# A change to a kernel

A Trainium2 kernel in raw Bass. Each change is traced through the code before it is run; then its result is given, and at the end why.

## The inputs

From the reference program:

~~~python
D_MODEL = 1024
BATCH = 1
SEQ = 1024
DEPTH = 1
DEC_BATCH = 8
DEC_SEQ = 1
PAST_LEN = 1024
PAGE_SIZE = 128
HEAD_DIM = 64
NSA_HEADS = 8
CMP_BLOCK = 32
SEL_BLOCK = 64
TOP_N = 16
WINDOW = 512
DIFF_HEADS = 4
DIFF_KV_HEADS = 2
DIFF_GROUP = DIFF_HEADS // DIFF_KV_HEADS
DIFF_VDIM = 2 * HEAD_DIM
NSA_WIDTH = NSA_HEADS * HEAD_DIM
DIFF_WIDTH = DIFF_HEADS * DIFF_VDIM
D_FF = ((8 * D_MODEL + 3 * 256 - 1) // (3 * 256)) * 256
Q_BLOCK = 128
CACHE_SIZES = (HEAD_DIM, HEAD_DIM, HEAD_DIM, HEAD_DIM, DIFF_KV_HEADS * 2 * HEAD_DIM, DIFF_KV_HEADS * DIFF_VDIM)
CACHE_W = sum(CACHE_SIZES)
WIN_W = 2 * HEAD_DIM
IN_SIZES = (NSA_WIDTH, CACHE_W, WIN_W, 3 * NSA_HEADS, DIFF_HEADS * 2 * HEAD_DIM, 2 * D_MODEL)
IN_W = sum(IN_SIZES)
FORCE_SCORE = 1e9
NEG_INF = -1e30
EPS = 1e-6
kernel_name = 'nsa_diffattn_gated_merge_step'
~~~

The reference program's inputs, by name, type and shape:

~~~text
x_prompt: float32 [1, 1024, 1024]
x_sample: float32 [8, 1, 1024]
cache_kv: float32 [1, 80, 128, 768]
state_win_kv: float32 [1, 8, 512, 128]
page_table: int32 [8, 8]
c_prompt: float32 [1, 1024]
c_sample: float32 [8, 1024]
w_ada: float32 [1, 1024, 6144]
b_ada: float32 [1, 6144]
norm1_g: float32 [1, 1024]
norm2_g: float32 [1, 1024]
w_in: float32 [1, 1024, 3992]
nsa_q_norm: float32 [1, 64]
nsa_k_norm: float32 [1, 3, 64]
nsa_cmp_wk: float32 [1, 32]
nsa_cmp_wv: float32 [1, 32]
nsa_cmp_pe: float32 [1, 32, 64]
diff_q_norm: float32 [1, 64]
diff_k_norm: float32 [1, 64]
diff_lambda: float32 [1, 4, 64]
diff_subln: float32 [1, 128]
w_br_nsa: float32 [1, 512, 1024]
w_br_diff: float32 [1, 512, 1024]
w_out: float32 [1, 1024, 1024]
w_ffn_in: float32 [1, 1024, 5632]
w_ffn_out: float32 [1, 2816, 1024]
~~~

## The kernel

This version passes the check below. Parts that the changes do not touch are left out, as marked.

~~~python
from contextlib import ExitStack
import numpy as np
from collections import namedtuple
import concourse.bass as bass
from concourse import mybir
F32 = mybir.dt.float32
F32R = mybir.dt.float32r
I32 = mybir.dt.int32
ALU = mybir.AluOpType
ACT = mybir.ActivationFunctionType
AX = mybir.AxisListType
ds = bass.ds
P = 128
D = 1024
KD = D // P
SEQ = 1024
TT = SEQ // P
# ... lines 18 to 27 left out
D_FF = 2816
# ... lines 29 to 37 left out
MC = 2 * D
TCH = NTOK // 3
assert ZCH * NZCH == ZW and TCH * 3 == NTOK
class Scope:
# ... lines 42 to 48 left out
            for x in Scope.cleared:
                self.nc.release_semaphore(x)
            for x in self.sems:
                self.nc.gpsimd.sem_clear(x)
            Scope.cleared = self.sems
        return self.stack.__exit__(*a)
    def sb(self, name, shape, dt=F32, side=None):
        return self.stack.enter_context(self.nc.sbuf_tensor(f"{self.tag}_{name}", shape, dt, side=side or self.side))
    def ps(self, name, shape, dt=F32):
        return self.stack.enter_context(self.nc.psum_tensor(f"{self.tag}_{name}", shape, dt))
    def sem(self, name):
        self.sems.append(self.nc.alloc_semaphore(f"{self.tag}_{name}"))
        return self.sems[-1]
    def pool_sem(self, name):
        return self.nc.alloc_semaphore(f"{self.tag}_{name}")
def f32(ap):
    return ap.bitcast(F32)
def modulation_and_h(nc, io, g):
    WC = 256
    NMOD = 6 * D // WC
    ZC = ZW // 8
# ... lines 70 to 76 stand in the diff
        whi = [s.sb(f"whi{i}", [P, KD, WC], F32R) for i in range(SPLITS)]
        wlo = [s.sb(f"wlo{i}", [P, KD, WC], F32R) for i in range(SPLITS)]
        c9 = s.sb("c9", [NC9, D])
        c18 = s.sb("c18", [P, KD, 2 * NC9], F32R)
        pick = s.sb("pick", [2 * NC9, NC9])
        mod = [s.sb(f"mod{i}", [2 * NC9, WC]) for i in range(2)]
        x = s.sb("x", [P, TT, D])
        xs = c9[0:NDEC, :]
        ssq = s.sb("ssq", [P, TT + 1])
        rstd = s.sb("rstd", [P, TT + 1])
        rows64 = s.sb("rows64", [64, P])
        biasT = s.sb("biasT", [P, 6 * KD])
        hf = s.sb("hf", [P, 3, 512])
        junk = hf[:].rearrange("p a b -> p (a b)")[:, 0:D]
        aT = s.sb("aT", [P, KD, NC9])
        hs = s.sb("hs", [P, KD, NDEC])
        pc = s.ps("pc", [P, KD, NC9])
        pm = [s.ps(f"pm{i}", [2 * NC9, WC]) for i in range(3)]
        pt = [s.ps(f"pt{i}", [P, 512]) for i in range(3)]
        pq = s.ps("pq", [P, 2, NC9])
        c_in, rows_in, w_in = s.sem("c_in"), s.sem("rows_in"), [s.sem(f"w_in{i}") for i in range(RAWS)]
        x_in, xs_in = [s.pool_sem(f"x_in{t}") for t in range(TT)], s.pool_sem("xs_in")
# ... lines 99 to 104 left out
        w_all = io["w_in"][0].rearrange("(k p) n -> p k n", p=P)
# ... lines 106 to 108 left out
        with nc.Block() as block:
            @block.sync
            def _(sp):
# ... lines 112 to 116 left out
                for p, (kind, n) in enumerate(SEQUENCE):
                    if p >= RAWS:
                        old, k = SEQUENCE[p - RAWS]
# ... lines 120 to 123 left out
                    if kind == "w":
                        sp.dma_start(wr[p % RAWS][:], w_ada[:, :, n * WC:(n + 1) * WC]).then_inc(w_in[p % RAWS], 16)
                    else:
                        sp.dma_start(wr[p % RAWS][:, :, 0:ZC], w_all[:, :, n * ZC:(n + 1) * ZC]).then_inc(w_in[p % RAWS], 16)
                load_constants(sp, io, g)
                sp.dma_start(g.graw0[:], w_all[:, :, C_M:C_M + P]).then_inc(g.graw_in, 16)
            def loaded(engine, m):
                engine.wait_ge(w_in[m % RAWS], m // RAWS * 16 + 16)
            @block.gpsimd
            def _(pool):
                pool.wait_ge(w_in[1], 16)
# ... lines 135 to 139 left out
            def _(act):
# ... lines 141 to 159 left out
                for p, (kind, n) in enumerate(SEQUENCE):
                    if kind == "w":
# ... lines 162 to 164 left out
                        act.activation(whi[n % SPLITS][:], wr[p % RAWS][:], ACT.Copy).then_inc(w_hi, 1)
# ... lines 166 to 174 left out
            def _(pe):
# ... lines 176 to 185 left out
                def mod_transposed(m):
                    pe.wait_ge(pm_read, place["w", m] + 1)
                    if m:
                        pe.wait_ge(modT_sb, m)
                    for q in range(2):
                        mm = pe.matmul(pq[:, q, :], mod[m % 2][:, q * P:(q + 1) * P], pick[:], start=True, stop=True)
                    mm.then_inc(modT_ps, 1)
# ... lines 193 to 200 left out
                        mm.then_inc(h_ps, 1)
                for p, (kind, n) in enumerate(SEQUENCE):
                    if p >= 3:
                        pe.wait_ge(pm_read, p - 2)
                    if kind == "w":
                        pe.wait_ge(w_lo, n + 1)
                        for k in range(KD):
                            for q, b in enumerate((whi, wlo)):
                                mm = pe.matmul(pm[p % 3][:], c18[:, k, :], b[n % SPLITS][:, k, :], start=(k == 0 and q == 0), stop=(k == KD - 1 and q == 1))
                    else:
                        loaded(pe, p)
                        pe.wait_ge(coef, 3)
                        for k in range(KD):
                            mm = pe.matmul(pm[p % 3][0:NDEC, 0:ZC], hs[:, k, :], wr[p % RAWS][:, k, 0:ZC], start=(k == 0), stop=(k == KD - 1))
                    mm.then_inc(pm_full, 1)
                    if p and SEQUENCE[p - 1][0] == "w":
                        mod_transposed(SEQUENCE[p - 1][1])
                    if p == UNIT0 - 1:
                        pe.wait_ge(xn_done, 1)
                        for k in range(KD):
# ... lines 221 to 227 stand in the diff
                dve.wait_ge(g.const_ready, 2)
                dve.tensor_tensor(pick[:], g.ident[0:2 * NC9, 0:NC9], g.ident[0:2 * NC9, NC9:2 * NC9], ALU.add).then_inc(picked, 1)
                dve.wait_ge(cT_ps, 1)
                dve.tensor_copy(c18[:, :, 0:NC9], pc[:]).then_inc(cT_done, 1)
                dve.wait_ge(cT_done, 1)
                dve.tensor_tensor(c18[:, :, NC9:2 * NC9], pc[:], f32(c18[:, :, 0:NC9]), ALU.subtract).then_inc(cT_done, 1)
                dve.wait_ge(r_ps, 1)
                dve.tensor_copy(g.gT[:], pt[0][:, 0:16]).then_inc(r_done, 1)
                dve.tensor_copy(biasT[:], pt[0][:, 16:64]).then_inc(r_done, 1)
                dve.wait_ge(r_done, 2)
                def read(p):
                    kind, n = SEQUENCE[p]
                    dve.wait_ge(pm_full, p + 1)
                    if kind == "w":
                        if n >= 2:
                            dve.wait_ge(modT_ps, n - 1)
                        dve.tensor_copy(mod[n % 2][:], pm[p % 3][:]).then_inc(pm_read, 1)
                    else:
                        dve.tensor_copy(g.zd[:, n * ZC:(n + 1) * ZC], pm[p % 3][0:NDEC, 0:ZC]).then_inc(pm_read, 1)
                def mod_biased(m):
                    dve.wait_ge(modT_ps, m + 1)
                    dve.tensor_tensor(g.modT[:, 2 * m:2 * m + 2, :], pq[:], biasT[:, 2 * m:2 * m + 2].unsqueeze(2).broadcast_to([P, 2, NC9]),
                                      ALU.add).then_inc(modT_sb, 1)
# ... lines 251 to 270 left out
                for p, (kind, n) in enumerate(SEQUENCE):
                    if kind == "w":
                        dve.wait_ge(w_hi, n + 1)
                        dve.tensor_tensor(wlo[n % SPLITS][:], wr[p % RAWS][:], f32(whi[n % SPLITS][:]), ALU.subtract).then_inc(w_lo, 1)
                    if p >= 1:
                        read(p - 1)
                    if p >= 2 and SEQUENCE[p - 2][0] == "w":
                        mod_biased(SEQUENCE[p - 2][1])
                    if p == RATE + 1:
                        dve.wait_ge(modT_sb, RATE)
                        dve.scalar_tensor_tensor(out=aT[:], in0=g.modT[:, KD:2 * KD, :], scalar=1.0,
                                                 in1=g.gT[:, 0:KD].unsqueeze(2).broadcast_to([P, KD, NC9]), op0=ALU.add, op1=ALU.mult).then_inc(coef, 1)
                        dve.wait_ge(sq_done, TT + 1)
                        dve.tensor_scalar(rstd[:], ssq[:], 1.0 / D, EPS, ALU.mult, ALU.add).then_inc(rstd_done, 1)
                        dve.wait_ge(std_done, 1)
                        dve.reciprocal(rstd[:], rstd[:]).then_inc(rstd_done, 1)
                        dve.wait_ge(rstd_done, 2)
                        dve.tensor_scalar(xs, xs, rstd[0:NDEC, TT:TT + 1], None, ALU.mult).then_inc(xn_done, 1)
                    if RATE + 1 <= p <= RATE + 4:
                        for t in range(2 * (p - RATE - 1), 2 * (p - RATE)):
                            normalised(t)
                    high_h(unit_at(p, 3))
# ... lines 293 to 300 stand in the diff
    NM6 = ZW // ZCH
    ORDER = Z_ORDER
    g.tsel = a.sb("tsel", [P, SEQ])
    g.twin = a.sb("twin", [P, WINDOW + P])
    g.tcmp = a.sb("tcmp", [P, TT * 32])
    g.seen = a.sb("seen", [P, TT * 32])
    g.rs = a.sb("rs", [P, TT, NG])
    rs = g.rs
    with Scope(nc, "z") as s:
        raw, hi0, lo0 = g.zraw[:], g.zhi[:], g.zlo[:]
        whi = [hi0, s.sb("whi1", [P, KD, ZCH], F32R)[:]]
        wlo = [lo0, s.sb("wlo1", [P, KD, ZCH], F32R)[:]]
        sq = [s.sb(f"sq{i}", [P, 8 * HD]) for i in range(2)]
        iot = s.sb("iot", [P, SEQ], I32)
        acc = g.z_banks + [s.ps(f"acc{i}", [P, 512]) for i in range(2)]
        w_in, raw_free, w_hi, w_lo = s.sem("w_in"), s.sem("raw_free"), s.sem("w_hi"), s.sem("w_lo")
        acc_full, z_done = s.sem("acc_full"), s.sem("z_done")
        sqd, ssd, means, roots, chain, rs_q, gat = (s.sem(x) for x in ("sqd", "ssd", "means", "roots", "chain", "rs_q", "gat"))
        iota, tabs, keeps, qp = s.sem("iota"), s.sem("tabs"), s.sem("keeps"), s.sem("qp")
        w = io["w_in"][0].rearrange("(k p) n -> p k n", p=P)
        closing = {1: ((C_QD, 8, 14),), 3: ((C_QN, NH, 0),), 5: ((C_SK, 1, 8), (C_DK, 4, 9), (C_WK, 1, 13))}
        units = [(n, t) for n in range(NM6) for t in range(TT)]
        turns = {u: i for i, u in enumerate((n, t) for n, t in units if n in closing)}
        with nc.Block() as block:
            @block.sync
            def _(sp):
                for n, c in enumerate(ORDER):
                    if n >= 2:
                        sp.wait_ge(raw_free, n - 1)
                        sp.dma_start(raw, w[:, :, c * ZCH:(c + 1) * ZCH]).then_inc(w_in, 16)
# ... lines 331 to 366 left out
            def _(act):
                for u, (n, t) in enumerate(units):
                    c = ORDER[n]
                    act.wait_ge(acc_full, u + 1)
                    act.activation(g.z[:, t, c * ZCH:(c + 1) * ZCH], acc[u % 6][:, 0:ZCH], ACT.Copy).then_inc(z_done, 1)
# ... lines 372 to 387 left out
            def _(dve):
# ... lines 389 to 393 left out
                def split(n):
                    j = n % 2
                    if n >= 2:
                        dve.wait_ge(w_in, n * 16 - 16)
# ... lines 398 to 459 left out
def prepare_keys(nc, io, g, a):
# ... lines 461 to 465 left out
    with Scope(nc, "keys") as s:
# ... lines 467 to 479 left out
        with nc.Block() as block:
            @block.scalar
            def _(act):
# ... lines 483 to 486 left out
                for i in range(6):
                    own = upper[i % 2]
                    act.wait_ge(kt, i // 2 + 1)
                    act.activation(g.kk[i][own, :], pk[i // 2 % 2][own, :], ACT.Copy).then_inc(khi, 1)
# ... lines 491 to 599 left out
def attention(nc, io, g):
    items, jobs = attention_stream()
    NU = 2 * TT
# ... lines 603 to 621 left out
    start, earlier, at_bank, holder = [], [], 0, [None] * BANKS
# ... lines 623 to 633 left out
    with Scope(nc, "nsa") as s:
# ... lines 635 to 673 left out
        with nc.Block() as block:
# ... lines 675 to 813 left out
            def _(act):
                def evacuate(t):
# ... lines 816 to 819 left out
                    act.activation(probT[t % 2][:, 0:n, :].rearrange("p a b -> p (a b)"), tp[0][:, 0:n * P],
                                   ACT.Copy).then_inc(tp_act, 1)
                def finish_two(t):
# ... lines 823 to 825 left out
                    act.activation(g.z[:, i, j * 2 * HD + C_QD:(j + 1) * 2 * HD + C_QD], o, ACT.Copy, scale=share2[:, i, 0:1]).then_inc(d_step, 1)
# ... lines 827 to 839 left out
                for n, (kind, x) in enumerate(items):
                    if kind == "queries":
                        h, half = x
                        act.wait_ge(q_ps, 2 * h + half + 1)
                        act.activation(qhi[h % 2][:, half * HALF:(half + 1) * HALF], sc[:, start[n]:start[n] + HALF], ACT.Copy).then_inc(q_hi, 1)
                    if kind == "two queries":
                        y, half = x
                        act.wait_ge(q2_ps, 2 * y + half + 1)
                        act.activation(q2hi[y % 2][:, half * HALF:(half + 1) * HALF], sc[:, start[n]:start[n] + HALF], ACT.Copy).then_inc(q2_hi, 1)
# ... lines 849 to 873 left out
            def _(dve):
# ... lines 875 to 887 left out
                def shares_of_two(t):
                    jb = jobs[t]
                    f, i, at, gate = jb.at // 4, jobs[t].tile, jb.at % NU - 3, jb.head * 3 + 1
# ... lines 891 to 897 left out
                    dve.tensor_tensor(r, r, g.G[:, low:high + 1:high - low, gate:gate + 2], ALU.mult).then_inc(shares, 1)
# ... lines 899 to 1029 left out
def tail(nc, io, g):
    KB = NH * HD // P
    NU = 4 * KB + 1
    NF = D_FF // P
    NO = 3 * KD
    LASTP = SEQ - 2 * TCH
    with Scope(nc, "tail") as s:
        pair = lambda a: a.rearrange("p (i k n) -> p i k n", i=2, n=P)
        raw, whi, wlo = pair(g.br_raw[:]), pair(g.br_hi[:]), pair(g.br_lo[:])
        raw, whi, wlo = ([a[:, i] for i in range(2)] for a in (raw, whi, wlo))
        gate = [a[:].rearrange("p (b t) -> p b t", b=2) for a in g.gates]
        flat = lambda a: a.rearrange("p k t -> p (k t)")
        chunk = [g.wo0[:]] + [g.wo14[:, i * 2048:(i + 1) * 2048] for i in range(4)] + [g.wo57[:, i * 2048:(i + 1) * 2048] for i in range(3)]
        wo_hi = [a[:, 0:1024].rearrange("p (k n) -> p k n", k=KD) for a in chunk]
        wo_lo = [a[:, 1024:2048].rearrange("p (k n) -> p k n", k=KD) for a in chunk]
        wo_raw = [g.raw1[:, i * KD:(i + 1) * KD, :] for i in range(2)]
        x2T = g.x2T[:]
        slots = [g.x_slots[:, i * D:(i + 1) * D] for i in range(4)] + [g.gates[1][:, i * D:(i + 1) * D] for i in range(2)]
        xt = [slots[t] if t < 6 else slots[t - 6] for t in range(TT)]
        xst = slots[2][0:NDEC, :]
        temp = [g.gates[0][:, i * TCH:(i + 1) * TCH] for i in range(6)]
        sq, part, rstd, t_n = temp[0:2], temp[2:4], temp[4], [temp[5], g.t1[:]]
        raw_u = [g.gates[1][:, 0:2 * D].rearrange("p (k n) -> p k n", k=2 * KD), g.raw1[:]]
        uhi = [g.uhi0[:], chunk[0].rearrange("p (k n) -> p k n", k=2 * KD)]
        ulo = [g.ulo0[:], chunk[1].rearrange("p (k n) -> p k n", k=2 * KD)]
        raw_o = [g.raw_o[:, i * D:(i + 1) * D] for i in range(2)]
        ohi, olo = [chunk[3 + i][:, 0:D] for i in range(2)], [chunk[3 + i][:, D:2 * D] for i in range(2)]
        a_hi = [g.wo57[:, 2 * i * NTOK:(2 * i + 1) * NTOK] for i in range(2)]
# ... lines 1058 to 1064 stand in the diff
        b_br = [bank[:, i, :] for i in range(6)]
        b_turn = [bank[:, i, :] for i in range(2, 8)]
        b_out = [bank[:, i, :] for i in (6, 7, 0, 1)]
        b_x = [bank[:, i, :] for i in (2, 3)]
# ... lines 1069 to 1075 stand in the diff
        wo_in, wo_hi_done, wo_split = [s.sem(f"wo_in{i}") for i in range(2)], s.sem("wo_hi_done"), s.sem("wo_split")
        x_in = [s.pool_sem(f"tail_x_in{t}") for t in range(TT + 1)]
        xT_ps, xT_sb, out_full, comb, d8_done = (s.sem(x) for x in ("xT_ps", "xT_sb", "out_full", "comb", "d8_done"))
        sq_done, added, ss_ps, mean, root, rs = (s.sem(x) for x in ("sq_done", "added", "ss_ps", "mean", "root", "rs"))
        t_done, h_hi_done, h_ready, hs_st, coef = (s.sem(x) for x in ("t_done", "h_hi_done", "h_ready", "hs_st", "coef"))
        u_in, o_in = [s.sem(f"u_in{i}") for i in range(2)], [s.sem(f"o_in{i}") for i in range(2)]
        raw_u_free, raw_o_free, u_hi_done, u_ready, o_hi_done, o_ready = (
            s.sem(x) for x in ("raw_u_free", "raw_o_free", "u_hi_done", "u_ready", "o_hi_done", "o_ready"))
        gate_full, val_full, silu_done, a_done, a_hi_done, a_ready = (
            s.sem(x) for x in ("gate_full", "val_full", "silu_done", "a_done", "a_hi_done", "a_ready"))
        o_full, o_read, tot0, fin_s, y_ps = (s.sem(x) for x in ("o_full", "o_read", "tot0", "fin_s", "y_ps"))
        y_sb, y_out = [s.sem(f"y_sb{i}") for i in range(2)], [s.sem(f"y_out{i}") for i in range(4)]
        w_a = io["w_br_nsa"][0].rearrange("(k p) n -> p k n", p=P)
        w_b = io["w_br_diff"][0].rearrange("(k p) n -> p k n", p=P)
        w_out = io["w_out"][0].rearrange("(k p) n -> p k n", p=P)
        gate_v = io["gate_d"].rearrange("(b r) t -> r b t", b=2)
        x_v = io["x_prompt"][0].rearrange("(t p) d -> p t d", p=P)
        w_u = io["w_ffn_in"][0].rearrange("(k p) n -> p k n", p=P)
        w_o = io["w_ffn_out"][0]
        y_v = io["y_p"][0].rearrange("(t p) d -> p t d", p=P)
        cols = [C_QN + k * P for k in range(KB)] + [C_QD + k * P for k in range(KB)]
        tok = lambda c: slice(c * TCH, (c + 1) * TCH)
        rows = lambda t: P if t < TT else NDEC
        part_w = lambda c: TCH if c < 2 else LASTP
        comb_at = lambda u: u + 1 if u < 2 * KD else 2 * (u + 1) - 2 * KD
        MERGED = KD + 2
        NORM_AT = {3: (0, 1, 2), 4: (3, 4, 5), 5: (6, 7)}
        BR_ALL = 6 * KD
        def oT(u):
            if u < NU - 1:
                half = slice(u // KD * 512, u // KD * 512 + 512)
                return b_turn[u % 6], g.oT_hi[:, u % KD, half], g.oT_lo[:, u % KD, half]
            return (b_turn[u % 6][:, 0:2 * KB * NDEC].rearrange("p (k t) -> p k t", k=2 * KB), g.oT_hi[:, :, SEQ:NTOK],
                    g.oT_lo[:, :, SEQ:NTOK])
        def channel(a, n):
            return a[:, n, :] if isinstance(n, int) else a[:, ds(n, 1), :].rearrange("p a t -> p (a t)")
        with nc.Block() as block:
            @block.sync
            def _(sp):
                with sp.Fori(0, KD // 2) as i:
                    for j in range(2):
                        n = i * 2 + j
# ... lines 1118 to 1123 stand in the diff
                    sp.dma_start(wo_raw[n % 2], w_out[:, :, n * P:(n + 1) * P]).then_inc(wo_in[n % 2], 16)
                with sp.Fori(0, NF // 2) as i:
                    for j in range(2):
                        f = i * 2 + j
                        sp.wait_ge(raw_u_free, f + 1)
                        sp.dma_start(raw_u[j][:, 0:KD, :], w_u[:, :, ds(f * P, P)]).then_inc(u_in[j], 16)
                        sp.dma_start(raw_u[j][:, KD:2 * KD, :], w_u[:, :, ds(f * P + D_FF, P)]).then_inc(u_in[j], 16)
                        sp.wait_ge(raw_o_free, f + 1)
                        sp.dma_start(raw_o[j], w_o[ds(f * P, P), :]).then_inc(o_in[j], 16)
                for t in range(TT + 1):
# ... lines 1134 to 1149 stand in the diff
                for t in range(4, 6):
                    pool.dma_start(xt[t], x_v[:, t, :]).then_inc(x_in[t], 16)
                for t in range(6, 8):
                    pool.wait_ge(xT_sb, 2 * (t - 6) + 2)
                    pool.dma_start(xt[t], x_v[:, t, :]).then_inc(x_in[t], 16)
                pool.wait_ge(xT_sb, 6)
                pool.dma_start(xst, io["x_sample"].rearrange("b t d -> (b t) d")).then_inc(x_in[TT], 16)
            def act_merge(act):
                def hi_branch(n, j, round):
                    act.wait_ge(w_in[j], round * 32 + 32)
                    act.wait_ge(w_free, n + 1)
                    act.activation(whi[j], raw[j], ACT.Copy).then_inc(w_hi, 1)
                def hi_merged(n, j):
                    act.wait_ge(merged, n + 1)
                    act.activation(channel(m_hi, n), gate[j][:, 0, :], ACT.Copy).then_inc(m_hi_done, 1)
                for u in range(NU):
                    act.wait_ge(oT_ps, u + 1)
                    act.activation(oT(u)[1], oT(u)[0], ACT.Copy).then_inc(oT_hi_done, 1)
                    if u == 3:
                        hi_branch(0, 0, 0)
                act.wait_ge(oT_split, NU)
                hi_branch(1, 1, 0)
                with act.Fori(0, KD // 2 - 1) as i:
# ... lines 1173 to 1176 left out
            def act_output(act):
                def hi_output_weights(n):
                    act.wait_ge(wo_in[n % 2], n // 2 * 16 + 16)
                    act.activation(wo_hi[n], wo_raw[n % 2], ACT.Copy).then_inc(wo_hi_done, 1)
                def x_evacuated(v):
                    t, half = v // 2, v % 2
                    act.wait_ge(xT_ps, v + 1)
                    if v < 2 * TT:
                        act.activation(x2T[:, half * 4:half * 4 + 4, t * P:(t + 1) * P], b_x[v % 2].rearrange("p (k t) -> p k t", k=4),
                                       ACT.Copy).then_inc(xT_sb, 1)
                    else:
                        act.activation(x2T[:, :, SEQ:NTOK], b_x[v % 2][:, 0:KD * NDEC].rearrange("p (k t) -> p k t", k=KD),
                                       ACT.Copy).then_inc(xT_sb, 1)
# ... lines 1190 to 1236 left out
            def hi_hidden(act, f, j):
                act.wait_ge(u_in[j], (f - j) * 16 + 32)
                act.activation(uhi[j], raw_u[j], ACT.Copy).then_inc(u_hi_done, 1)
            def silu(act, f, j, c):
# ... lines 1241 to 1243 left out
                act.activation(sg[(j + c) % 2], pg[(j + c) % 2][:, 0:TCH], ACT.Silu).then_inc(silu_done, 1)
            def act_ffn(act):
                def hi_output(f, j):
                    act.wait_ge(o_in[j], (f - j) * 8 + 16)
                    act.activation(ohi[j], raw_o[j], ACT.Copy).then_inc(o_hi_done, 1)
                def silus(f, j):
                    silu(act, f, j, 0)
                    hi_output(f, j)
                    for c in range(1, 3):
                        silu(act, f, j, c)
                hi_output(0, 0)
                for c in range(1, 3):
                    silu(act, 0, 0, c)
                with act.Fori(0, NF // 2 - 1) as i:
                    for j in range(2):
                        f = i * 2 + j
                        act.wait_ge(val_full, f * 3 + 3)
                        hi_hidden(act, f + 2, j)
                        silus(f + 1, 1 - j)
                silus(NF - 1, 1)
# ... lines 1264 to 1272 stand in the diff
                act_output(act)
                act_ffn(act)
            def pe_merge(pe):
                def turned(u):
                    if u >= 6:
                        pe.wait_ge(oT_split, u - 5)
                    if u < NU - 1:
                        col = cols[u % KD]
                        for q in range(4):
                            mm = pe.transpose(b_turn[u % 6][:, q * P:(q + 1) * P], g.z[:, u // KD * 4 + q, col:col + P], g.ident[:])
                    else:
                        for k in range(2 * KB):
                            mm = pe.transpose(b_turn[u % 6][:, k * NDEC:(k + 1) * NDEC], g.zdo[:, k * P:(k + 1) * P],
                                              g.ident[0:NDEC, 0:NDEC])
                    mm.then_inc(oT_ps, 1)
                def branch(j, c, b):
                    for k in range(b * KB, (b + 1) * KB):
                        for q, (w, o) in enumerate(((whi, g.oT_hi), (wlo, g.oT_hi), (whi, g.oT_lo))):
                            mm = pe.matmul(b_br[c * 2 + b][:, 0:TCH], w[j][:, k, :], o[:, k, tok(c)],
                                           start=(k == b * KB and q == 0), stop=(k == (b + 1) * KB - 1 and q == 2))
# ... lines 1293 to 1313 left out
                with pe.Fori(0, KD // 2 - 1) as i:
# ... lines 1315 to 1325 left out
            def pe_output(pe):
# ... lines 1327 to 1342 left out
                for u in range(3 * KD):
                    c, n = u // KD, u % KD
                    if n == 0:
                        pe.wait_ge(m_split, KD + c)
# ... lines 1347 to 1364 left out
            def hidden(pe, f, j, before=None):
                pe.wait_ge(u_ready, f + 1)
                for c in range(3):
# ... lines 1368 to 1372 left out
                    for v, (banks, full) in enumerate(((pg, gate_full), (pv, val_full))):
# ... lines 1374 to 1380 left out
                        if before is not None:
                            output(pe, before, 1 - j, 2 * c + v)
            def output(pe, f, j, p):
                if p == 0:
                    pe.wait_ge(o_ready, f + 1)
                c = p // 2
                pe.wait_ge(a_ready, f * 3 + c + 1)
                for k in range(p % 2 * 4, p % 2 * 4 + 4):
                    u = c * KD + k
                    pe.wait_ge(o_read, f * NO + u + 1)
                    for q, (a, w) in enumerate(((a_hi, ohi), (a_hi, olo), (a_lo, ohi))):
                        mm = pe.matmul(po[u % 4][:, 0:TCH], w[j][:, k * P:(k + 1) * P], a[j][:, tok(c)], start=(q == 0), stop=(q == 2))
                    mm.then_inc(o_full, 1)
            def pe_ffn(pe):
                def back(t):
                    c = (t * P + P - 1) // TCH
                    if t < TT:
                        pe.wait_ge(o_read, (NF - 1) * NO + (c + 1) * KD + 4)
                    else:
                        pe.wait_ge(fin_s, 2)
                    for half, banks in enumerate((pg, pv)):
                        if t >= 2:
                            pe.wait_ge(y_sb[half], t - 1)
                        for q in range(4):
                            mm = pe.transpose(banks[t % 2][0:rows(t), q * P:(q + 1) * P], x2T[:, half * 4 + q, t * P:t * P + rows(t)], g.ident[:])
                        mm.then_inc(y_ps, 1)
                hidden(pe, 0, 0)
                with pe.Fori(0, NF // 2 - 1) as i:
                    hidden(pe, i * 2 + 1, 1, before=i * 2)
                    hidden(pe, i * 2 + 2, 0, before=i * 2 + 1)
                hidden(pe, NF - 1, 1, before=NF - 2)
                for p in range(4):
                    output(pe, NF - 1, 1, p)
# ... lines 1414 to 1422 stand in the diff
                pe_merge(pe)
                pe_output(pe)
                pe_ffn(pe)
            def dve_merge(dve):
                def lo_branch(n, j):
                    dve.wait_ge(w_hi, n + 1)
                    dve.tensor_tensor(wlo[j], raw[j], f32(whi[j]), ALU.subtract).then_inc(w_lo, 1)
                    dve.wait_ge(w_lo, n + 1)
                    dve.sem_inc(raw_free, 1)
                def gated_product(n, j, c, b):
                    dve.wait_ge(br_full, n * 6 + c * 2 + b + 1)
                    gt = gate[j][:, b, tok(c)]
                    dve.tensor_tensor(gt, b_br[c * 2 + b][:, 0:TCH], gt, ALU.mult).then_inc(prod, 1)
                def merge(n, j, round):
                    lo_branch(n + 1, 1 - j)
                    dve.wait_ge(gate_in[j], round * 16 + 16)
                    for c in range(3):
                        for b in range(2):
                            gated_product(n, j, c, b)
                    dve.sem_inc(w_free, 1)
                    dve.wait_ge(prod, n * 6 + 12)
                    dve.tensor_tensor(gate[j][:, 0, :], gate[j][:, 0, :], gate[j][:, 1, :], ALU.add).then_inc(merged, 1)
                    dve.wait_ge(m_hi_done, n + 1)
                    dve.tensor_tensor(channel(m_lo, n), gate[j][:, 0, :], f32(channel(m_hi, n)), ALU.subtract).then_inc(m_split, 1)
                    dve.wait_ge(m_split, n + 1)
                    dve.sem_inc(gate_free, 1)
                def merge_last(n, j):
                    dve.wait_ge(gate_in[j], n // 2 * 16 + 16)
                    for c in range(3):
# ... lines 1452 to 1454 left out
                        both, first, second = m_hi[:, n, tok(c)], gate[j][:, 0, tok(c)], gate[j][:, 1, tok(c)]
# ... lines 1456 to 1459 left out
                        dve.tensor_tensor(m_lo[:, n, tok(c)], first, f32(both), ALU.subtract).then_inc(m_split, 1)
# ... lines 1461 to 1463 left out
                dve.sem_inc(gate_free, 2)
# ... lines 1465 to 1476 left out
                with dve.Fori(0, KD // 2 - 1) as i:
# ... lines 1478 to 1484 left out
            def split_hidden(dve, f, j):
                dve.wait_ge(u_hi_done, f + 1)
                dve.tensor_tensor(ulo[j], raw_u[j], f32(uhi[j]), ALU.subtract).then_inc(u_ready, 1)
                dve.wait_ge(u_ready, f + 1)
                dve.sem_inc(raw_u_free, 1)
            def activated(dve, f, j, c):
# ... lines 1491 to 1493 left out
                dve.tensor_tensor(av[b], pv[b][:, 0:TCH], sg[b], ALU.mult).then_inc(a_done, 1)
            def dve_output(dve):
# ... lines 1496 to 1514 left out
                def rooted(c):
# ... lines 1516 to 1518 left out
                    dve.tensor_scalar(rstd, b_ss, 1.0 / D, EPS, ALU.mult, ALU.add).then_inc(mean, 1)
# ... lines 1520 to 1593 left out
            def dve_ffn(dve):
                def split_output(f, j):
                    dve.wait_ge(o_hi_done, f + 1)
                    dve.tensor_tensor(olo[j], raw_o[j], f32(ohi[j]), ALU.subtract).then_inc(o_ready, 1)
                    dve.wait_ge(o_ready, f + 1)
                    dve.sem_inc(raw_o_free, 1)
                def gated(f, j, before=None):
                    for c in range(3):
                        n = f * 3 + c
                        if before is not None:
                            accumulate(before, 2 * c)
# ... lines 1605 to 1611 left out
                        if before is not None:
                            accumulate(before, 2 * c + 1)
                        if c == 1:
                            split_output(f, j)
                def accumulate(f, p):
                    c = p // 2
                    for k in range(p % 2 * 4, p % 2 * 4 + 4):
                        u = c * KD + k
                        here = x2T[:, k, c * TCH:c * TCH + part_w(c)]
                        dve.wait_ge(o_full, f * NO + u + 1)
                        mm = dve.scalar_tensor_tensor(out=here, in0=po[u % 4][:, 0:part_w(c)], scalar=g.modT[:, 5 * KD + k, NDEC:NC9], in1=here,
                                                      op0=ALU.mult, op1=ALU.add)
                        if c < 2:
                            mm.then_inc(o_read, 1)
                    if c == 2:
                        four = total_s[:, p % 2 * 4:p % 2 * 4 + 4, :]
                        dve.tensor_tensor(four, four, bank[:, 4:8, LASTP:TCH], ALU.add).then_inc(o_read, 4)
                dve.wait_ge(tot0, 1)
                gated(0, 0)
                with dve.Fori(0, NF // 2 - 1) as i:
                    for j in range(2):
                        f = i * 2 + j
                        dve.wait_ge(val_full, f * 3 + 3)
                        split_hidden(dve, f + 2, j)
                        gated(f + 1, 1 - j, before=f)
                gated(NF - 1, 1, before=NF - 2)
                for p in range(4):
# ... lines 1639 to 1657 stand in the diff
                dve_merge(dve)
                dve_output(dve)
                dve_ffn(dve)
def load_constants(act, io, g):
    gains = [io["nsa_q_norm"][0:1, :]] + [io["nsa_k_norm"][0, i:i + 1, :] for i in range(3)] + \
        [io["diff_k_norm"][0:1, :], io["diff_q_norm"][0:1, :]]
    for i, gn in enumerate(gains):
        act.dma_start(g.gain[:, i, :], gn.broadcast_to([P, HD])).then_inc(g.loads, 16)
    act.dma_start(g.subln[:], io["diff_subln"][0:1, :].broadcast_to([P, 2 * HD])).then_inc(g.loads, 16)
    act.dma_start(g.lamb[:].rearrange("p a b -> p (a b)"),
                  io["diff_lambda"].rearrange("l a b -> l (a b)").broadcast_to([P, 4 * HD])).then_inc(g.loads, 16)
    for q in range(4):
        quarter = slice(32 * q, 32 * q + 32)
        act.dma_start(g.pe4[quarter, :], io["nsa_cmp_pe"][0]).then_inc(g.loads, 16)
        act.dma_start(g.wcol[quarter, 0:1], io["nsa_cmp_wk"].rearrange("l c -> c l")).then_inc(g.loads, 16)
        act.dma_start(g.wcol[quarter, 1:2], io["nsa_cmp_wv"].rearrange("l c -> c l")).then_inc(g.loads, 16)
def gates_and_decode(nc, io, g):
    NM = MC // P
    NP = NDEC // 2
    R = 16
    NW = WINDOW // P
# ... lines 1679 to 1684 left out
    with Scope(nc, "dec") as s:
# ... lines 1686 to 1688 left out
        gate = [s.sb(f"gate{i}", [P, TCH]) for i in range(3)]
# ... lines 1690 to 1751 left out
        w_in = [s.pool_sem(f"w_in{i}") for i in range(2)]
# ... lines 1753 to 1766 left out
        nm_done, nmT_ps, diag_done, mb_ps, shifted, exps, sums, pv, o_done = (
            s.sem(x) for x in ("nm_done", "nmT_ps", "diag_done", "mb_ps", "shifted", "exps", "sums", "pv", "o_done"))
        o_out, od_in = s.pool_sem("o_out"), s.sem("od_in")
        z_in, z_hi, z_lo, z_early = s.sem("z_in"), s.sem("z_hi"), s.sem("z_lo"), s.sem("z_early")
        w = io["w_in"][0].rearrange("(k p) n -> p k n", p=P)
# ... lines 1772 to 1774 left out
        with nc.Block() as block:
            @block.sync
            def _(sp):
# ... lines 1778 to 1783 left out
                for p in range(NP):
                    pages = []
                    for x in range(2):
# ... lines 1787 to 1791 left out
                        for pg in range(NPAGE):
                            n = (2 * p + x) * NPAGE + pg
                            page = sp.value_load(ptab[0:1, n:n + 1], min_val=0, max_val=io["cache_kv"].shape[1] - 1)
                            sp.dma_start(kin[:, x, pg, :], io["cache_kv"][0, ds(page, 1), :, 0:KW].rearrange("a p c -> (a p) c")
# ... lines 1796 to 1798 left out
                    if p >= 2:
                        sp.wait_ge(pv, 2 * (p - 1))
                    for x in range(2):
                        rows = io["state_win_kv"][0, 2 * p + x].rearrange("(t p) c -> p t c", p=P)
                        sp.dma_start(kwin[:, :, x, :], rows[:, :, 0:HD]).then_inc(wk_in, 16)
                        sp.dma_start(wval[p % 2][:, :, x, :], rows[:, :, HD:2 * HD]).then_inc(wv_in[p % 2], 16)
                    if p:
                        sp.wait_ge(pv, 2 * p)
# ... lines 1807 to 1814 left out
                    for x in range(2):
                        for pg in range(NPAGE):
                            n = (2 * p + x) * NPAGE + pg
                            page = sp.value_load(ptab[0:1, n:n + 1], min_val=0, max_val=io["cache_kv"].shape[1] - 1)
                            sp.dma_start(vin[:, x, pg, :], io["cache_kv"][0, ds(page, 1), :, KW:CACHE_W].rearrange("a p c -> (a p) c")
# ... lines 1820 to 1833 left out
            def _(pool):
                def load_weights(n):
                    if n >= 2:
                        pool.wait_ge(raw_free, n - 1)
                    pool.dma_start(raw[n % 2][:], w[:, :, C_M + n * P:C_M + (n + 1) * P]).then_inc(w_in[n % 2], 16)
# ... lines 1839 to 1867 left out
                flat = wcw[:].rearrange("p t n -> p (t n)")
                for v in range(2):
                    for j in range(4):
                        o = v * 32 + j
                        pool.tensor_copy(flat[:, o:o + 68 * (NPAGE - 1) + 1:68], g.wcmp[:, v, 28 + j:29 + j].broadcast_to([P, NPAGE])).then_inc(cst, 1)
# ... lines 1873 to 1881 left out
                for H in range(HALVES):
                    if H % 6 == 1 and H // 6 + 2 < NM:
                        load_weights(H // 6 + 2)
                    for p in range(NP):
                        h = H - OFF - STEP * p
                        if h == 0:
# ... lines 1888 to 1894 left out
                            if p:
                                pool.wait_ge(pv, 2 * p - 1)
# ... lines 1897 to 1906 left out
            def _(act):
# ... lines 1908 to 1913 left out
                def gates(G):
# ... lines 1915 to 1918 left out
                    act.activation(gate[c][:], gacc[G % 2][:, 0:TCH], ACT.Sigmoid).then_inc(acc_free, 1)
                    act.wait_ge(acc_free, G + 1)
                    act.dma_start(io["gate_d"][n * P:(n + 1) * P, c * TCH:(c + 1) * TCH], gate[c][:]).then_inc(gate_out[c], 16)
# ... lines 1922 to 1929 left out
                for H in range(HALVES):
                    if H % 2 == 0 and H:
                        gates(H // 2 - 1)
                    for p in range(NP):
# ... lines 1934 to 1941 left out
                        if 1 <= h < 1 + NY:
# ... lines 1943 to 1946 left out
                            act.activation(kT[at % 3][:], kt[at % 2][:], ACT.Copy).then_inc(kt_sb, 1)
# ... lines 1948 to 1966 left out
            def _(pe):
# ... lines 1968 to 2052 left out
                def values(p, part):
                    new = lambda at: sco[0:1, at:at + R]
                    if part == 0:
# ... lines 2056 to 2061 left out
                        mm.then_inc(pv, 1)
# ... lines 2063 to 2071 left out
                    else:
# ... lines 2073 to 2076 left out
                        if part == 3:
                            pe.matmul(odf[0:R, :], new(S_DIF + NPAGE * R), vnew[:, 256:768], start=False, stop=True).then_inc(pv, 1)
# ... lines 2079 to 2138 left out
            def _(dve):
# ... lines 2140 to 2144 left out
                def split(n):
# ... lines 2146 to 2148 left out
                    else:
                        dve.wait_ge(w_in[j], (n + 1) // 2 * 16)
# ... lines 2151 to 2311 left out
                def outputs(p):
                    dve.wait_ge(pv, 2 * p + 2)
# ... lines 2314 to 2411 left out
def trunk_step(nc, io):
    g = Globals()
    Scope.cleared = []
    with Scope(nc, "g") as s:
# ... lines 2416 to 2462 left out
        with Scope(nc, "late") as late:
# ... lines 2464 to 2467 left out
            g.gates = [late.sb(f"gate{i}", [P, 2 * NTOK]) for i in range(2)]
# ... lines 2469 to 2474 left out
            with Scope(nc, "l1") as o:
                g.x_slots = o.sb("x_slots", [P, 4 * D])
# ... lines 2477 to 2485 left out
            with Scope(nc, "l3") as o:
                o.sb("to_raw_o", [P, 4 * D + KD * NTOK + 2 * D])
                g.raw_o = o.sb("raw_o", [P, 2 * D])
                o.sb("to_act", [P, KD * NTOK - 4 * D + 4 * NTOK])
                g.act = o.sb("act", [P, 4 * TCH])
            tail(nc, io, g)
_OUTS = [("y_p", (1, SEQ, D)), ("y_s", (NDEC, 1, D)), ("kv_p", (1, 1, SEQ, CACHE_W)),
         ("kv_s", (1, NDEC, 1, CACHE_W)), ("win_p", (1, 1, WINDOW, 128)), ("win_s", (1, NDEC, WINDOW, 128))]
_SCRATCH = [("mod_d", (NC9, 6 * D)), ("gate_d", (MC, NTOK)), ("x2_d", (SEQ, D)), ("x2s_d", (NDEC, D)), ("new_d", (NDEC, C_G - C_CK)), ("dec_d", (NDEC * 8, 5 * HD))]
# ... lines 2495 to 2513 left out
~~~

## The check

Each version is built for the chip and then run in the instruction-level simulator with its race detector on. The run must end, and the outputs must be finite and agree with the reference within bounds. A version can fail by a data race, a semaphore race, a deadlock, NaN or inf, wrong values, a read of memory that it has not written, or a refusal by the build. The simulator fills memory that was never written with NaN and refuses most reads of bytes that still belong to an earlier tile.

## Change 1, to the kernel above

~~~diff
--- before.py
+++ after.py
@@ -70,7 +70,7 @@
     NZ = ZW // ZC
     RAWS, SPLITS = 3, 3
     RATE, UNIT0 = 8, 12
-    SEQUENCE = [("w", m) for m in range(12)] + [x for i in range(NZ) for x in (("w", 12 + i), ("z", i))] + [("w", m) for m in range(12 + NZ, NMOD)]
+    SEQUENCE = [("w", m) for m in range(NMOD)] + [("z", i) for i in range(NZ)]
     place = {x: p for p, x in enumerate(SEQUENCE)}
     with Scope(nc, "mod") as s:
         wr = [s.sb(f"wr{i}", [P, KD, WC]) for i in range(RAWS)]
@@ -221,7 +221,6 @@
                             mm = pe.transpose(pc[:, k, 0:NDEC], xs[:, k * P:(k + 1) * P], g.ident[0:NDEC, 0:NDEC])
                         mm.then_inc(hs_ps, 1)
                     turned(unit_at(p))
-                mod_transposed(NMOD - 1)
             @block.vector
             def _(dve):
                 dve.memset(ssq[:], 0.0).then_inc(ss0, 1)
@@ -293,8 +292,6 @@
                     if p == UNIT0:
                         decode_h()
                 read(len(SEQUENCE) - 1)
-                for m in range(NMOD - 2, NMOD):
-                    mod_biased(m)
 Z_AHEAD = 4
 Z_ORDER = [4, 5, 0, 1, 2, 3]
 def project_token_major(nc, io, g, a):
@@ -1058,7 +1055,7 @@
         a_lo = [g.wo57[:, (2 * i + 1) * NTOK:(2 * i + 2) * NTOK] for i in range(2)]
         sg = [g.act[:, i * TCH:(i + 1) * TCH] for i in range(2)]
         av = [g.act[:, (2 + i) * TCH:(3 + i) * TCH] for i in range(2)]
-        y = [flat(r)[:, i * D:(i + 1) * D] for r in raw_u for i in range(2)]
+        y = [flat(r)[:, i * D:(i + 1) * D] for r in raw_u for i in range(2)] + raw_o + slots[0:3]
         aT, hs, d8, total_s, ones = g.aT, g.hs, g.d8, g.total_s, g.ones
         m_hi, m_lo = h_hi, h_lo = g.words_hi, g.words_lo
         bank = s.ps("bank", [P, 8, 512])
@@ -1069,7 +1066,7 @@
         b_ss = bank[:, 4, 0:TCH]
         pg, pv = [bank[:, i, :] for i in (2, 0)], [bank[:, i, :] for i in (3, 1)]
         po = [bank[:, 4 + i, :] for i in range(4)]
-        w_in, gate_in = [s.sem(f"w_in{i}") for i in range(2)], [s.pool_sem(f"tail_gate_in{i}") for i in range(2)]
+        w_in, gate_in = [s.sem(f"w_in{i}") for i in range(2)], [s.sem(f"gate_in{i}") for i in range(2)]
         oT_ps, oT_hi_done, oT_split = s.sem("oT_ps"), s.sem("oT_hi_done"), s.sem("oT_split")
         raw_free, w_hi, w_lo, w_free, gate_free = (s.sem(x) for x in ("raw_free", "w_hi", "w_lo", "w_free", "gate_free"))
         br_full, prod, merged, m_hi_done, m_split = (s.sem(x) for x in ("br_full", "prod", "merged", "m_hi_done", "m_split"))
@@ -1118,6 +1115,8 @@
                         sp.wait_ge(raw_free, n + 1)
                         sp.dma_start(raw[j][:, 0:KB, :], w_a[:, :, ds(n * P, P)]).then_inc(w_in[j], 16)
                         sp.dma_start(raw[j][:, KB:2 * KB, :], w_b[:, :, ds(n * P, P)]).then_inc(w_in[j], 16)
+                        sp.wait_ge(gate_free, n + 1)
+                        sp.dma_start(gate[j], gate_v[ds(n * P, P), :, :]).then_inc(gate_in[j], 16)
                 for n in range(KD):
                     if n >= 2:
                         sp.wait_ge(wo_split, n - 1)
@@ -1134,16 +1133,12 @@
                     for i in range(2):
                         sp.wait_ge(y_sb[i], t + 1)
                     sp.dma_start(y_v[:, t, :] if t < TT else io["y_s"].rearrange("b t d -> (b t) d"),
-                                 y[t % 4][0:rows(t)]).then_inc(y_out[t % 4], 16)
+                                 y[t][0:rows(t)]).then_inc(y_out[t % 4], 16)
                 for i in range(4):
                     sp.wait_ge(y_out[i], 16 * len(range(i, TT + 1, 4)))
             @block.gpsimd
             def _(pool):
-                with pool.Fori(0, KD // 2) as i:
-                    for j in range(2):
-                        n = i * 2 + j
-                        pool.wait_ge(gate_free, n + 1)
-                        pool.dma_start(gate[j], gate_v[ds(n * P, P), :, :]).then_inc(gate_in[j], 16)
+                pool.wait_ge(m_split, 2)
                 for t in range(4):
                     pool.dma_start(xt[t], x_v[:, t, :]).then_inc(x_in[t], 16)
                 pool.wait_ge(m_split, MERGED)
@@ -1264,9 +1259,7 @@
                 act.wait_ge(u_ready, NF)
                 for t in range(TT + 1):
                     act.wait_ge(y_ps, 2 * t + 1)
-                    if t >= 4:
-                        act.wait_ge(y_out[t % 4], t // 4 * 16)
-                    act.activation(y[t % 4][0:rows(t), 0:512], pg[t % 2][0:rows(t), :], ACT.Copy).then_inc(y_sb[0], 1)
+                    act.activation(y[t][0:rows(t), 0:512], pg[t % 2][0:rows(t), :], ACT.Copy).then_inc(y_sb[0], 1)
             @block.scalar
             def _(act):
                 act_merge(act)
@@ -1414,9 +1407,11 @@
                 pe.wait_ge(a_done, 3 * NF + 2)
                 for t in range(2):
                     back(t)
-                for p in range(4, 6):
-                    output(pe, NF - 1, 1, p)
-                for t in range(2, TT + 1):
+                output(pe, NF - 1, 1, 4)
+                for t in range(2, 5):
+                    back(t)
+                output(pe, NF - 1, 1, 5)
+                for t in range(5, TT + 1):
                     back(t)
             @block.tensor
             def _(pe):
@@ -1639,19 +1634,19 @@
                     accumulate(NF - 1, p)
                 def returned(t):
                     dve.wait_ge(y_ps, 2 * t + 2)
-                    if t >= 4:
-                        dve.wait_ge(y_out[t % 4], t // 4 * 16)
-                    dve.tensor_copy(y[t % 4][0:rows(t), 512:D], pv[t % 2][0:rows(t), :]).then_inc(y_sb[1], 1)
+                    dve.tensor_copy(y[t][0:rows(t), 512:D], pv[t % 2][0:rows(t), :]).then_inc(y_sb[1], 1)
                 for t in range(2):
                     returned(t)
-                for p in range(4, 6):
-                    accumulate(NF - 1, p)
+                accumulate(NF - 1, 4)
+                for t in range(2, 5):
+                    returned(t)
+                accumulate(NF - 1, 5)
                 dve.wait_ge(o_read, NF * NO + 4)
                 dve.tensor_tensor(total_s[:], total_s[:], g.modT[:, 5 * KD:6 * KD, 0:NDEC], ALU.mult).then_inc(fin_s, 1)
                 dve.wait_ge(fin_s, 1)
                 late = x2T[:, :, SEQ:NTOK]
                 dve.tensor_tensor(late, late, total_s[:], ALU.add).then_inc(fin_s, 1)
-                for t in range(2, TT + 1):
+                for t in range(5, TT + 1):
                     returned(t)
             @block.vector
             def _(dve):
~~~

### Trace

1. Hunks in order.
 - (a) `SEQUENCE` becomes 24 `w` then 8 `z`; it touches `wr`, `whi`, `wlo`, `pm`, `mod`, `pq`, `w_in`, `pm_full`, `pm_read`, `modT_ps`, `modT_sb`.
 - (b) The trailing `mod_transposed(NMOD - 1)` goes (PE).
 - (c) The trailing two `mod_biased` go (DVE).
 - (d) `y` grows from 4 to 9 slots: four in `raw_u`, two in `raw_o`, `slots[0:3]`.
 - (e) `gate_in` turns from `pool_sem` into `sem`.
 - (f) Gate loads join the SP loop behind `gate_free`.
 - (g) Stores read `y[t]`; the Pool gate loop becomes `pool.wait_ge(m_split, 2)`.
 - (h) ACT loses its `y_out` wait.
 - (i) PE order: `output` 4, `back(2..4)`, `output` 5, `back(5..8)`.
 - (j) DVE mirrors it and loses its `y_out` wait.

2. Sequence length. NMOD = 6*1024/256 = 24 and NZ = 8. The old list has 12 + 16 + 4 = 32 entries, the new one 24 + 8 = 32. Every `w` and every `z` appears once, both in ascending order, so `place["w", m]` = m.

3. Are the last transposes still made? PE at p calls `mod_transposed` when `SEQUENCE[p - 1]` is `w`. At p = 24 that is m = 23. Entry 31 is `z`, so nothing is left over. DVE calls `mod_biased(SEQUENCE[p - 2][1])`; p = 25 gives 23. The removed tails would have been duplicates. Both closed.

4. Can the long run of `w` block?
 - At p = 15, PE waits `pm_read` >= 13 (`read(12)`, at DVE p = 13), then issues the w15 group. `mod_transposed(14)` then waits `pm_read` >= 15 (`read(14)`, DVE p = 15) and `modT_sb` >= 14 (`mod_biased(13)`, DVE p = 15).
 - DVE p = 15 needs `pm_full` >= 15, given by PE at p = 14; `read(14)` needs `modT_ps` >= 13, i.e. m = 12, made at PE p = 13. `mod_biased(13)` needs `modT_ps` >= 14, made at PE p = 14.
 - Nothing points forward. `pq` is rewritten only after `modT_sb` >= m, and `mod[n % 2]` only after `modT_ps` >= n - 1.

5. The `z` part. At p = 24 PE waits `loaded(pe, 24)`, which is `w_in[0]` >= 144, and `coef` >= 3. The gain and decode work sits at DVE p = 9 and p = 12 (`decode_h`), well earlier. The last trip p = 31 waits `pm_read` >= 29, and `read(31)` after the loop waits `pm_full` >= 32. `unit_at`, the SP reuse waits and the ACT split waits are left out. The printed calls of `unit_at` index by p and SP's reuse looks up `SEQUENCE[p - RAWS]`, and the length is unchanged.

6. Gate loads on SP: can SP's order close a cycle?
 - `gate_free` starts with `dve.sem_inc(gate_free, 2)` and gains one per merge, so gate n needs merge n - 2.
 - n = 0 and 1 pass on the initial 2. n = 2 waits 3, i.e. merge(0). Merge(0) needs `lo_branch(1)`, hence w1, which SP issues right after gate 0, and gate 0 itself.
 - n = 4: gate 4 needs merge(2), which needs `lo_branch(3)`, hence w3, issued before gate 3, and gate 2. All precede gate 4 on SP.
 - n = 7: gate 7 waits 8, merge(5), which needs w6 and gate 5. Both are earlier.
 - ACT's `hi_branch(n + 2)` needs w(n+2), behind gate(n+1), behind merge(n-1). Whatever its hidden position around `hi_merged(n)`, it never needs merge(n+1). `w_free` for it is raised inside merge(n) before the `m_hi_done` wait. No cycle.

7. Is the SP gate transfer legal and its semaphore clean? It is a plain F32 copy with no cast, 256 runs of 4128 bytes, far below the 65,535 descriptors per engine that the Trainium skill's DMA page gives for HWDGE. Gate n+2 on `gate_in[j]` is issued only after DVE has passed the wait for gate n and finished that merge, so only one load per semaphore is in flight. As a scope semaphore it is cleared like its neighbour `w_in`, and DVE has waited its final count (n = 6 and n = 7 both reach 64).

8. Earlier loads into `x_slots`: what might still be read there? The old Pool loop ended at `gate_free` >= 8, i.e. merge(5); now `m_split` >= 2, i.e. merge(1).
 - The allocation lines are partly left out, so candidates are taken by lifetime. `g.z` and `g.zdo` are read by the `turned` transposes. Merge(0) takes all three token chunks, whose `branch` matmuls read every column of `oT`, so every transpose had to finish first. The chain PE, `br_full`, DVE, `m_split`, Pool orders them.
 - `oT_hi`, `oT_lo`, the branch weights and both gates are still used in merges 6 and 7, after the old release, so the old version already required them to be apart from `x_slots`.
 - No tail buffer's printed use ends between merge 1 and merge 5. Slots 4 and 5, which do lie in `gates[1]`, keep `MERGED`. Closed on the printed lifetimes.

9. `y` slots 4 and 5 in `raw_o`. ACT writes y[4] after `y_ps` >= 9. Could DVE still be reading `raw_o[0]` in `split_output(20)`? PE reached `back(4)` after `output(NF - 1, 1, 0)` waited `o_ready` >= 22, which DVE raises after both splits. For DVE's half, ACT's reads ended before `o_hi_done` 22, which DVE waited. The input DMAs were waited through `o_in`. Ordered.

10. `y` slots 6 to 8 in `slots[0:3]`. The printed uses are the x tiles that the PE turns before the FFN. Were `uhi0` or `ulo0` laid over them, PE's last read is in `hidden(20, 0)`. The writes wait for `y_ps` from `back(6)` onward, and the Trainium skill's TensorE page says matmuls complete in program order. `x2T` is filled while the slots are live, so it is separate. y[8] uses 8 rows, all written by both engines. Nine indices, nine entries.

11. Removed `y_out` waits: each y is now written once, so there is no reuse. Stores wait `y_sb[i]` >= t + 1 on both engines. Several stores share `y_out[0]` (t = 0, 4, 8), yet the only wait is the full 48. An intermediate count is never tested.

12. New end order, with TCH = 344. `back(2)`, `back(3)`, `back(4)` have last columns 383, 511, 639, so c = 1 and the wait is (NF-1)*24 + 20: chunk 1 complete. `back(5)` ends at 767, c = 2, and waits +28, given by `accumulate(NF - 1, 5)`. `accumulate` 4 and 5 write columns 688 to 1023; `back(2..4)` reads 256 to 639. No overlap.

13. Counts: `output` 4 waits up to +20; `output` 5 waits +21 to +24, and DVE's bulk `then_inc(o_read, 4)` in `accumulate` 4 gives +24. `back(4)` needs `y_sb` >= 3, `returned(2)`, whose `y_ps` >= 6 is met by `back(2)`. `back(6)` needs `returned(4)`, before `accumulate` 5. `back(7)` needs `returned(5)`, after `fin_s`, which waits only for `o_read`. `back(8)` needs `fin_s` 2 and `returned(6)`. No cycle.

14. Banks: transposes write 0 to 3, outputs 4 to 7. `back` reuses a bank pair only after `y_sb` for t - 2, while DVE's accumulation reads 4 to 7 and PE holds `output` 5 behind `o_read`. No two engines meet in one bank.

15. Weighing: no fault was found. The riskiest new access is the early write of `x_slots`, closed by `pool.wait_ge(m_split, 2)` through merge(0)'s dependence on all transposes; the hidden layout keeps some doubt. Next is the reuse of `raw_o`, closed by `pe.wait_ge(o_ready, f + 1)`. The forecast is a pass.

Verdict before the run: it passes the check (chance of passing: 88 in 100).

### Result

The version passed the check.

## Why change 1 passed

A near version failed with a data race:

~~~text
PsumBankConflict: PSUM bank conflict (core 0): DVE READ(mod_pq) and the earlier PE WRITE(mod_pq) both use PSUM bank 7, partitions 0-31, and nothing orders them: the earlier instruction is PE instruction #579 and engine DVE is only synchronized with PE instructions through #577.
Prior Instruction I-1069 :  PE Matmult out=[dt.float32@mod_pq_set+9:[[18, 128], [1, 9]]] in=[dt.float32@mod_pick_set:[[9, 18], [1, 9]], dt.float32@mod_mod1_set+128:[[256, 18], [1, 128]]] start_tensor_calc=True stop_tensor_calc=True tile_size=(32, 128) tile_position=(0, 0)  update:S[mod_modT_ps]++1
[cut]
~~~

From that version to this one:

~~~diff
--- before.py
+++ after.py
@@ -222,5 +222,4 @@
                         mm.then_inc(hs_ps, 1)
                     turned(unit_at(p))
-                mod_transposed(NMOD - 1)
             @block.vector
             def _(dve):
@@ -294,6 +293,4 @@
                         decode_h()
                 read(len(SEQUENCE) - 1)
-                for m in range(NMOD - 2, NMOD):
-                    mod_biased(m)
 Z_AHEAD = 4
 Z_ORDER = [4, 5, 0, 1, 2, 3]
~~~

The weak spot is `pq`, one PSUM buffer shared by every modulation pair. With all 24 `w` entries first, PE at p = 24 runs `mod_transposed(23)` and DVE at p = 25 runs `mod_biased(23)`. Each rewrite for m waits `pe.wait_ge(modT_sb, m)` and each read waits `dve.wait_ge(modT_ps, m + 1)`, so writer and reader alternate.

The near version kept the old tails. The repeated `mod_transposed(NMOD - 1)` waits only `modT_sb` >= 23 and `pm_read` >= 24, both already met. DVE's repeated `mod_biased(22)` and `mod_biased(23)` wait `modT_ps` >= 23 and >= 24, already reached in the loop, so nothing orders them after the extra transposes. The message shows this: PE #579 writes `mod_pq_set+9` from `mod_mod1_set+128`, which is q = 1 of m = 23, while DVE is synchronized only through #577. The DVE reader is likely one of the two repeated `mod_biased` calls.

In the kernel before the change the last entries were `w`, so the tails were the first calls for those m and their counts were fresh. The rule is in the code's counts; the PSUM page gives the bank rule: two engines must not use one bank and quadrant at once.

On a chip. No chip run of this version is shown, and a pass in the simulator leaves that open.

The trace in hindsight. The forecast was right. Step 3 decided the point the near run exposes: m = 23 is transposed at p = 24 and biased at p = 25, so the tails "would have been duplicates". Step 4 gave the alternation on `pq`.

Step 8 rested on left-out allocation lines for `x_slots`; the pass settles that doubt for the simulator only. Step 5 left `unit_at` and the SP reuse waits unseen, settled likewise. Step 3 did not say that keeping the duplicates would race, only that they were redundant.

To carry over. When a work sequence is reordered so that a pipelined loop already drains its last items, check that the epilogue calls go too: a repeated call waits for counts already reached and orders nothing on the shared PSUM bank.
